# Mixer block: recurrence, window and memory attention, gated merge, routed experts

A Trainium2 kernel in Tile, and a series of changes to it. Each change is traced through the code, then its result is given.

The kernel projects normalised tokens with split float32r matmuls, runs a two-direction recurrence in units of 128 tokens, and stores intermediate planes in DRAM scratch tiles. The attention loop then takes 24 window items and 16 memory items through the parts listed in `PIPE`, each part at its own lag, while the generators in `side` load the next operands and `group_norm` finishes the recurrence output. Scores, transposes and products go to PSUM banks handed out by `abank`; ScalarE and VectorE move them to SBUF, and the results land as high and low halves in `yh` and `yl`. A gated merge, an output projection with routing, and an expert loop with gathers and accumulating scatters follow. Tile generates the semaphores, and the `bufs` count of each tag bounds how many items may be in flight.

## The kernel

This version passes the check below. Parts that the changes do not touch are left out, as marked.

~~~python
import math
from contextlib import ExitStack
import numpy as np
import concourse.bass as bass
import concourse.tile as tile
from concourse import mybir
from concourse._compat import with_exitstack
import concourse._compat as _compat
def _warn_once_fixed(msg, *args, **kwargs):
    kwargs.pop("level", None)
_compat.warn_once_per_call_stack = _warn_once_fixed
_compat.log.warn_once_per_call_stack = _warn_once_fixed
try:
    import concourse.bass as _b
    _b.log.warn_once_per_call_stack = _warn_once_fixed
except Exception:
    pass
F32 = mybir.dt.float32
F32R = mybir.dt.float32r
I32 = mybir.dt.int32
U32 = mybir.dt.uint32
AF = mybir.ActivationFunctionType
OP = mybir.AluOpType
AX = mybir.AxisListType
PSUM = bass.MemoryType.PSUM
DRAM = bass.MemoryType.DRAM
S = 1024
D = 1024
NM = 256
NE = 16
CAP = 128
FF = 2048
KD = 8
NCH = 2
NT = NCH * 64
NSTEP = S // NT
NB = 12 * NCH
CEXP = math.exp(-0.5)
NEG = -1.0e30
RAWB, SPLB = 14, 4
DGE = 8192
LAG = (9, 9, 9, 3, 3, 3, 2, 2, 1)
WOS = (3, 4, 5, 6)
NRV = 5
GN0 = 2
SCB = 1
WB0, WBK = 2, 4
PIPE = (("out", 5), ("exp", 1), ("recip", 2), ("trans", 3), ("mix", 4), ("score", 0))
NB_ = dict(s=2, tr=2, gn=1, av=1)
PSEQ = "E A | B X | x0 | r0 | s0 o0 x1 | r1 | s1 o1 L | | T"
PRI, XTB = None, 3
# ... lines 52 to 82 left out
_CARR, _CAT = shape_constants()
_SCAN = np.ones((128, S // 64, 65), np.float32)
_SCAN[:, :, 0] = 0.0
NL = S // 64 * 65
_PAR = {}
# ... lines 88 to 123 left out
BOFF = [0, 288, 672, 960]
WSUM = sum(NCOL[t] for t in CTYPE)
def window_bias(rpb, rh, ct):
    cg = (0, 1, 3)[ct]
    r, c = 8 * rh + np.arange(8), 16 * cg + np.arange(16)
# ... lines 129 to 139 left out
def block_kernel(ctx: ExitStack, tc: tile.TileContext, T, out, dbg=None, upto=99):
    nc = tc.nc
    dbg = dbg or {}
    V, A, G, PE, SP = nc.vector, nc.scalar, nc.gpsimd, nc.tensor, nc.sync
    LO, UP = slice(0, 64), slice(64, 128)
    dram = ctx.enter_context(tc.tile_pool(name="dram", bufs=1, space=DRAM))
    def scratch(name, shape):
        if name in dbg:
            return dbg[name]
        t = dram.tile(list(shape), F32, name=name)
        return t
    cp = ctx.enter_context(tc.tile_pool(name="cp", bufs=1))
    cst = cp.tile([128, _CARR.shape[1]], F32, name="cst")
    par = cp.tile([128, T["par"].shape[1]], F32, name="par")
    def C(n):
        return cst[:, _CAT[n][0]:_CAT[n][1]]
    def P_(n, i):
        return par[:, _PAR[n][0] + i:_PAR[n][0] + i + 1]
    ident = C("ident")
    mhalf = cp.tile([128, 16], F32, name="mhalf")
    V.memset(mhalf, -0.5)
    def row_b(name, pool):
        t = pool.tile([128, D], F32, name="grow")
        src = T[name]
        A.dma_start(t, bass.AP(tensor=src.tensor, offset=src.offset, ap=[[0, 128], [1, D]]))
        return t
    pz = [scratch(f"pz{d}", (15, 128, S)) for d in range(2)]
    pl = [scratch(f"pl{d}", (3, 128, NL)) for d in range(2)]
    plat = scratch("plat", (1, 128, S))
    pna = scratch("pna", (9, 128, S))
    pmq = scratch("pmq", (2, 128, S))
    pgt = scratch("pgt", (24, 128, S))
    pkv = scratch("pkv", (4, 128, NM))
    bon = [scratch(f"bon{d}", (3, 128, S)) for d in range(2)]
    yrw = [scratch(f"yrw{d}", (3, 128, S)) for d in range(2)]
    acc = scratch("acc", (S, D))
    h2d = scratch("h2d", (S, D))
    def rinv_of(ss, dst, n, inv_n, eps):
        t = cp.tile([128, 16], F32, name="rinv_t", bufs=2)
        V.tensor_scalar(t[:, :n], ss, inv_n, eps, op0=OP.mult, op1=OP.add)
        G.tensor_tensor(dst, t[:, :n], mhalf[:, :n], op=OP.pow)
    def newton(y, x, t):
        V.tensor_scalar(y.bitcast(I32), x.bitcast(I32), 1, None, op0=OP.logical_shift_right)
        V.tensor_scalar(y.bitcast(I32), y.bitcast(I32), -1, 0x5f3759df, op0=OP.mult, op1=OP.add)
        for _ in range(3):
            V.tensor_mul(t, y, y)
            V.scalar_tensor_tensor(t, t, -0.5, x, op0=OP.mult, op1=OP.mult)
            V.scalar_tensor_tensor(y, t, 1.5, y, op0=OP.add, op1=OP.mult)
    def split(pool, raw, shape, name, bufs, eng=None):
        hi = pool.tile(shape, F32R, name=name + "h", bufs=bufs)
        lo = pool.tile(shape, F32R, name=name + "l", bufs=bufs)
        split_to(hi, lo, raw, eng)
        return hi, lo
    def split_to(hi, lo, src, eng=None):
        if eng:
            eng.tensor_copy(hi, src)
        else:
            A.activation(hi, src, AF.Copy)
        V.tensor_sub(lo, src, hi.bitcast(F32))
    def mm3(out_, k_, K, lh, ll, rh, rl):
        PE.matmul(out_, lh, rh, start=(k_ == 0), stop=False)
        PE.matmul(out_, ll, rh, start=False, stop=False)
        PE.matmul(out_, lh, rl, start=False, stop=(k_ == K - 1))
    pre_ctx = ExitStack()
    pps = pre_ctx.enter_context(tc.tile_pool(name="pps", bufs=1, space=PSUM, reuse_waits="tile"))
    nqx = ExitStack()
    nq = nqx.enter_context(tc.tile_pool(name="nq", bufs=1))
    kq = [nq.tile([128, S], F32, name=n) for n in ("kt0", "q0")]
    pctx = ExitStack()
    pp = pctx.enter_context(tc.tile_pool(name="pp", bufs=1, reuse_waits="tile"))
    def pbank():
        return pps.tile([128, 512], F32, name="acc", bufs=2)
    def norm_T(pool, tps, src, ntile, grow, hi, lo):
        for i in range(ntile):
            with tc.high_priority(PRI):
                xt = pool.tile([128, D], F32, name="xt", bufs=XTB)
                SP.dma_start(xt, src[i * 128:(i + 1) * 128, :])
            sq = pool.tile([128, D], F32, name="sq", bufs=1)
            ss = pool.tile([128, 2], F32, name="ss", bufs=2)
            A.activation(sq, xt, AF.Square, accum_out=ss[:, 0:1])
            rinv_of(ss[:, 0:1], ss[:, 1:2], 1, 1.0 / D, 1e-6)
            h = pool.tile([128, D], F32, name="h", bufs=2)
            V.scalar_tensor_tensor(h, xt, ss[:, 1:2], grow, op0=OP.mult, op1=OP.mult)
            for b in range(2):
                p = tps.tile([128, 512], F32, name="tr", bufs=5)
# ... lines 225 to 228 left out
    def project(rawp, w, j0, j1, rh, rl, n, func, scale, dst):
        for j in range(j0, j1):
            with tc.high_priority(100):
                raw = rawp.tile([128, KD, 128], F32, name="wraw", bufs=3)
                SP.dma_start(raw, w[j])
                wh, wl = split(pp, raw, [128, KD, 128], "w", 2)
            for s0 in range(0, n, 512):
# ... lines 236 to 239 left out
                with tc.high_priority():
                    po = pp.tile([128, 512], F32, name="po", bufs=2)
                    A.activation(po[:, :m], p[:, :m], func, scale=scale)
                SP.dma_start(dst[j - j0][:, s0:s0 + m], po[:, :m])
    hhi = pp.tile([128, KD, S], F32R, name="hhi")
    hlo = pp.tile([128, KD, S], F32R, name="hlo")
    with tc.tile_pool(name="wp", bufs=1, side="right", reuse_waits="tile") as wp:
        with (tc.tile_pool(name="np", bufs=1, side="right", reuse_waits="tile") as npool,
              tc.tile_pool(name="tps", bufs=1, space=PSUM, reuse_waits="tile") as tps):
            mhi = npool.tile([128, KD, NM], F32R, name="mhi")
            mlo = npool.tile([128, KD, NM], F32R, name="mlo")
            gm = npool.tile([128, D], F32, name="gm")
            gx = npool.tile([128, D], F32, name="gx")
# ... lines 253 to 260 left out
        with (tc.tile_pool(name="qp", bufs=1, side="right", reuse_waits="tile") as qp,
              tc.tile_pool(name="qps", bufs=1, space=PSUM, reuse_waits="tile") as qps):
            hw0 = qp.tile([128, 12], F32, name="hw0")
            V.tensor_scalar(hw0, par[:, _PAR["w0"][0]:_PAR["a0"][1]], 0.5, None, op0=OP.mult)
            hka = qp.tile([128, 6], F32, name="hka")
# ... lines 266 to 268 left out
            omu = qp.tile([128, 18], F32, name="omu")
            V.tensor_scalar(omu, par[:, _PAR["mu"][0]:_PAR["mu"][1]], -1.0, 1.0, op0=OP.mult, op1=OP.add)
            omw = qp.tile([128, 2], F32, name="omw")
            V.tensor_scalar(omw, par[:, _PAR["muwa"][0]:_PAR["muwa"][1]], -1.0, 1.0, op0=OP.mult, op1=OP.add)
            ldb = qp.tile([128, 1], F32, name="ldb")
            V.memset(ldb, -0.5 * CEXP)
            bork = qp.tile([128, 3, 128], F32, name="bork")
            for j in range(3):
                V.tensor_scalar(bork[:, j], C("ones128"), P_("rk", j), None, op0=OP.mult)
            lora = qp.tile([128, 2, 384], F32, name="lora")
            A.dma_start(lora, T["lora"])
            scan = qp.tile([128, NL], F32, name="scan")
            A.dma_start(scan, T["scan"])
            def qbank(tag="z", bufs=3):
                return qps.tile([128, 512], F32, name=tag, bufs=bufs)
            halves = (slice(0, 512), slice(512, 1024))
            def row(n, name, bufs):
                with tc.high_priority():
                    raw = wp.tile([128, KD, 128], F32, name="wraw", bufs=3)
                    SP.dma_start(raw, T["wt"][n])
                    wh, wl = split(pp, raw, [128, KD, 128], "w", 2)
                pf = qp.tile([128, S + 2], F32, name=name, bufs=bufs)
# ... lines 291 to 298 left out
            def mixed(d, pf, om, mu, name, bufs):
                cur, sh = (slice(1, S + 1), slice(0, S)) if d == 0 else (slice(S, 0, -1), slice(S + 1, 1, -1))
                m = qp.tile([128, S], F32, name=name, bufs=bufs)
                A.activation(m, pf[:, cur], AF.Copy, scale=om)
                V.scalar_tensor_tensor(m, pf[:, sh], mu, m, op0=OP.mult, op1=OP.add)
                return m
# ... lines 305 to 310 left out
            def lora_out(d, g, j):
                q = (LO, UP)[g]
                t = qp.tile([128, S], F32, name="tw", bufs=2)
# ... lines 314 to 318 left out
            for j in range(3):
                kf = row(5 + j, "pf", PFB)
                K, kk = [], []
                pn = qps.tile([128, 2, 8, 2], F32, name="pn", bufs=1)
                for d in range(2):
                    m = mixed(d, kf, omu[:, d * 9 + 3 + j:d * 9 + 4 + j], P_("mu", d * 9 + 3 + j), f"K{d}", 1)
                    K.append(m)
                    sq = qp.tile([128, S], F32, name="sq", bufs=1)
# ... lines 327 to 329 left out
                rn = qp.tile([128, 3, 32], F32, name="rn", bufs=2)
                V.tensor_scalar(rn[:, 0], pn.rearrange("p d i h -> p (d i h)"), 1e-24, None, op0=OP.max)
                newton(rn[:, 1], rn[:, 0], rn[:, 2])
                for d in range(2):
                    t0 = lora_out(d, 0, j)
                    L = qp.tile([128, S // 64, 65], F32, name="L", bufs=1)
                    V.memset(L[:, :, 0:1], 0.0)
                    A.activation(L[:, :, 1:65], t0.rearrange("p (c t) -> p c t", t=64), AF.Identity, scale=-0.5 * CEXP, bias=ldb)
                    L = L.rearrange("p c t -> p (c t)")
                    V.tensor_tensor_scan(L, scan, L, 0.0, op0=OP.mult, op1=OP.add)
                    SP.dma_start(pl[d][j], L)
                    rb = qp.tile([128, 8, 2, 64], F32, name="rb", bufs=1)
                    A.activation(rb.rearrange("p i h c -> p (i h) c"),
                                 rn[:, 1, 16 * d:16 * d + 16, None].to_broadcast([128, 16, 64]), AF.Copy)
                    kn = qp.tile([128, S], F32, name="kn", bufs=1)
# ... lines 345 to 351 left out
                    uu = qp.tile([128, S], F32, name=f"uu{d}", bufs=1)
# ... lines 353 to 359 left out
                R = []
# ... lines 361 to 365 left out
                for d in range(2):
                    m = mixed(d, vf, omu[:, d * 9 + 6 + j:d * 9 + 7 + j], P_("mu", d * 9 + 6 + j), "VV", 1)
                    SP.dma_start(pz[d][12 + j], m)
                    bo = qp.tile([128, S], F32, name="bo", bufs=1)
# ... lines 370 to 377 left out
    rps = rps_ctx.enter_context(tc.tile_pool(name="rps", bufs=1, space=PSUM, reuse_waits="tile"))
    rctx = ExitStack()
    rp = rctx.enter_context(tc.tile_pool(name="rp", bufs=1, side="right", reuse_waits="tile"))
    def big():
        return rps.tile([128, 3, 2, 2, 64], F32, name="sc", bufs=1)
    def one():
        return rps.tile([128, 3, 128], F32, name="tr", bufs=2)
    def chb():
        return rps.tile([128, 3, 64], F32, name="ch", bufs=2)
    XE, RE = V, None
    nsel = rp.tile([128, 2], F32, name="nsel")
    V.tensor_scalar(nsel, C("hsel"), -1.0, None, op0=OP.mult)
    NU, ARB = 3, 3
    Tbd = []
    for i in range(NU):
        t = rp.tile([128, NCH, 3, 2, 64], F32, name=f"Tbd{i}")
# ... lines 394 to 396 left out
    for i in range(2):
        t = rp.tile([128, NCH, 3, 2, 64], F32, name=f"lob{i}")
# ... lines 399 to 403 left out
    def newG():
        return rp.tile([128, 3, 2, 2, 64], F32, name="Gst", bufs=3)
# ... lines 406 to 411 left out
    def load_unit(u):
        d, s = units[u]
        t0 = s * NT
        ld = rp.tile([128, 3, NCH, 65], F32, name="ld", bufs=2)
        SP.dma_start(ld.rearrange("p j c t -> p j (c t)"), pl[d][:, :, s * NCH * 65:(s + 1) * NCH * 65].rearrange("j p t -> p j t"))
        pt = rp.tile([128, 12, NT], F32, name="pt", bufs=2)
        SP.dma_start(pt, pz[d][0:12, :, t0:t0 + NT].rearrange("j p t -> p j t"))
        XV = rp.tile([128, 3, NCH, 64], F32, name="XV", bufs=NU + 1)
# ... lines 420 to 423 left out
    def prep(u):
# ... lines 425 to 429 left out
        def st_E():
            o["E"] = E = rp.tile([128, 3, NCH, 65], F32, name="E", bufs=1)
            A.activation(E, ld, AF.Exp)
            A.activation(ld, ld, AF.Exp, scale=-1.0)
        def st_A():
            o["pc"] = pc = rp.tile([128, 3, NCH, 1], F32, name="pc", bufs=NU + 1)
            E = o["E"]
            V.tensor_copy(pc, E[:, :, :, 64:65])
            o["AR"] = AR = rp.tile([128, 3, NCH, 2, 2, 64], F32, name="AR", bufs=ARB)
            for h in range(2):
                V.scalar_tensor_tensor(fl(AR[:, :, :, 1, h]), fl(ch(R)), C("hsel")[:, h:h + 1], fl(E[:, :, :, 1:65]), op0=OP.mult, op1=OP.mult)
        def st_B():
            E, AR = o["E"], o["AR"]
            for h in range(2):
                V.scalar_tensor_tensor(fl(AR[:, :, :, 0, h]), fl(ch(kk)), nsel[:, h:h + 1], fl(E[:, :, :, 0:64]), op0=OP.mult, op1=OP.mult)
        def st_X():
            o["XB"] = XB = rp.tile([128, 3, NCH, 2, 64], F32, name="XB", bufs=NU)
# ... lines 447 to 449 left out
            o["LT"] = rp.tile([128, NCH, 3, 64], F32, name="LT", bufs=NU)
            o["LB"] = []
        def st_x(c):
            o["x"] = split(rp, o["XB"][:, :, c].rearrange("p j a t -> p j (a t)"), [128, 3, 128], "xs", SCB, XE)
        def st_r(c):
            o["r"] = split(rp, o["AR"][:, :, c].rearrange("p j a h t -> p j (a h t)"), [128, 3, 256], "rs", SCB, RE)
        def st_s(c):
            sc = big()
            for j in range(3):
                mm3(sc[:, j].rearrange("p a h t -> p (a h t)"), 0, 1, o["x"][0][:, j], o["x"][1][:, j], o["r"][0][:, j], o["r"][1][:, j])
            o["sc"] = sc
        def st_o(c):
# ... lines 462 to 464 left out
            LB = rp.tile([128, 3, 2, 64], F32, name="LB", bufs=2 * ARB)
# ... lines 466 to 469 left out
        def st_L():
            ldr = dram.tile([NB, 32, 32], F32, name="ldr", bufs=2)
            for qi, h, b, q in quad:
                SP.dma_start(ldr.rearrange("(g q) s t -> q s g t", q=4)[qi],
                             o["LT"][q, :, :, 32 * b:32 * b + 32].rearrange("p c j t -> p (c j) t"))
            o["ldr"] = ldr
        def st_T():
            lt = rp.tile([4 * NB, 32, 32], F32, name="blk", bufs=2)
            for e in range(4):
                SP.dma_start(lt[NB * e:NB * e + NB], o["ldr"])
            pre[u] = [(o["XB"], XV), o["pc"], o["AR"], o["LT"], o["LB"], lt]
# ... lines 481 to 489 left out
    def t_inverse(u):
        lt = pre[u][5]
        tt = rp.tile([4 * NB, 8, 32], F32, name="tinv", bufs=1)
        tm = rp.tile([4 * NB, 8, 32], F32, name="tmul", bufs=1)
# ... lines 494 to 501 left out
        tdr = dram.tile([NB, 32, 32], F32, name="tdr", bufs=2)
# ... lines 503 to 510 left out
    def chain(u):
# ... lines 512 to 514 left out
        ysb = rp.tile([128, 3, NT], F32, name="ysb", bufs=2)
# ... lines 516 to 519 left out
        def keys(c):
# ... lines 521 to 527 left out
            bk = rp.tile([128, 3, 128], F32, name="bk", bufs=2)
# ... lines 529 to 533 left out
        def decay(c):
            sp = rp.tile([128, 3, 64], F32, name="sp", bufs=2)
            for h, q in enumerate((LO, UP)):
                V.tensor_mul(sp[q], gs[c][q, :, 0, h, :], pc[q, :, c].to_broadcast([64, 3, 64]))
            return sp
# ... lines 539 to 543 left out
        for c in range(NCH):
# ... lines 545 to 551 left out
            u0s = rp.tile([128, 3, 64], F32, name="u0s", bufs=2)
# ... lines 553 to 559 left out
            u1s = rp.tile([128, 3, 64], F32, name="u0s", bufs=2)
# ... lines 561 to 565 left out
            ws = rp.tile([128, 3, 64], F32, name="u0s", bufs=2)
# ... lines 567 to 591 left out
            else:
                e = NT - 1 - c * 64
                dst = ysb[:, :, e:(e - 64 if e >= 64 else None):-1]
            A.activation(dst, y, AF.Copy)
            yield
        Gst[d] = gs[NCH]
        SP.dma_start(yrw[d][:, :, ta:ta + NT].rearrange("j p t -> p j t"), ysb)
        yield
    def fill_gen():
        jobs = []
        for j0, j1, fn, sc_, dst in ((11, 14, AF.Copy, 0.125, pna[0:3]), (14, 20, AF.Copy, 1.0, pna[3:9]),
                                     (20, 22, AF.Copy, 0.125, pmq), (22, 46, AF.Tanh, 0.5, pgt)):
            jobs += [(j, fn, sc_, dst[j - j0]) for j in range(j0, j1)]
        jobs = jobs[:NFILL]
        raws, ops = {}, {}
        def load(n):
            if n < len(jobs):
                raws[n] = pp.tile([128, KD, 128], F32, name="wraw", bufs=1)
                SP.dma_start(raws[n], T["wt"][jobs[n][0]])
        def prepw(n):
            if n < len(jobs):
                ops[n] = split(pp, raws.pop(n), [128, KD, 128], "w", 2)
        pend = []
        def evac():
            while pend:
                p, n, s0 = pend.pop()
                _, fn, sc_, dst = jobs[n]
                po = pp.tile([128, 512], F32, name="po", bufs=2)
                A.activation(po, p, fn, scale=sc_)
                SP.dma_start(dst[:, s0:s0 + 512], po)
        load(0)
        prepw(0)
        load(1)
        for n in range(len(jobs)):
            wh, wl = ops.pop(n)
            for s0 in (0, 512):
                p = pbank()
                for k in range(KD):
                    for i, (l, r) in enumerate(((wh, hhi), (wl, hhi), (wh, hlo))):
                        PE.matmul(p, l[:, k], r[:, k, s0:s0 + 512], start=(k == 0 and i == 0), stop=(k == KD - 1 and i == 2))
                        if k == 0 and i == 2:
                            evac()
                        if s0 == 0 and k == 6 and i == 0:
                            prepw(n + 1)
                            load(n + 2)
                        yield
                pend.append((p, n, s0))
        evac()
        while True:
            yield
# ... lines 642 to 644 left out
    with tc.manual_schedule():
# ... lines 646 to 652 left out
        for k in range(-2, len(units)):
            gens = []
            if k == len(units) - 3:
                for t, src in zip(kq, (pna[3], pna[0])):
                    SP.dma_start(t, src)
            if k >= 0:
                gens.append(chain(k))
            if 0 <= k + 1 < len(units):
                gens.append(t_inverse(k + 1))
            if k + 2 < len(units):
                gens.append(prep(k + 2))
            while gens:
                gens = [g for g in gens if next(g, 0) is None]
# ... lines 666 to 678 left out
    aps = aps_ctx.enter_context(tc.tile_pool(name="aps", bufs=1, space=PSUM, reuse_waits="tile"))
    ap = yctx.enter_context(tc.tile_pool(name="ap_", bufs=1, side="right", reuse_waits="tile"))
    mqx = ExitStack()
    mp = mqx.enter_context(tc.tile_pool(name="mq", bufs=1, reuse_waits="tile"))
    yh = mp.tile([128, KD, S], F32R, name="yh")
    yl = mp.tile([128, KD, S], F32R, name="yl")
    gqx = ExitStack()
    gq = gqx.enter_context(tc.tile_pool(name="gnp", bufs=1, reuse_waits="tile"))
    def abank(tag):
        return aps.tile([128, 2, 512] if tag == "s" else [128, 512], F32, name=tag, bufs=NB_[tag])
    def group_norm():
        g2 = gq.tile([128, 384], F32, name="g2")
        SP.dma_start(g2, T["g2"])
        lg = gq.tile([128, S], F32, name="lg")
        SP.dma_start(lg, plat[0])
        its = [(t0, j) for t0 in (0, 512) for j in range(3)]
        ld = {}
        def load(n):
            if n < len(its):
                t0, j = its[n]
                ld[n] = []
                for nm, src in (("y0", yrw[0]), ("y1", yrw[1]), ("b0", bon[0]), ("b1", bon[1])):
                    t = gq.tile([128, 512], F32, name=nm, bufs=2)
                    SP.dma_start(t, src[j][:, t0:t0 + 512])
                    ld[n].append(t)
        load(0)
        yield
        for n, (t0, j) in enumerate(its):
            load(n + 1)
            y0, y1, b0, b1 = ld.pop(n)
            G.tensor_tensor(y0, y0, y1, op=OP.add)
            G.tensor_tensor(b0, b0, b1, op=OP.add)
            if n == 0:
                A.activation(lg, lg, AF.Tanh, scale=0.5)
                G.tensor_scalar(lg, lg, 0.5, 0.5, op0=OP.mult, op1=OP.add)
            yield
            yield
            pcb = abank("gn")
            PE.matmul(pcb, C("cent"), y0, start=True, stop=True)
            A.activation(y1, pcb, AF.Copy)
            A.activation(b1, pcb, AF.Square)
            yield
            pn = abank("gn")
            for i in range(4):
                PE.matmul(pn[:, 2 * i:2 * i + 2], b1[:, i * 128:(i + 1) * 128], C("hsel"), start=True, stop=True)
            rn = gq.tile([128, 8], F32, name="grn", bufs=2)
            rinv_of(pn[:, 0:8], rn, 8, 1.0 / 64, 64e-5)
            rb = gq.tile([128, 8, 64], F32, name="grb", bufs=1)
            yield
            yield
            A.activation(rb, rn[:, :, None].to_broadcast([128, 8, 64]), AF.Copy)
            yield
            pb = abank("gn")
            for i in range(4):
                PE.transpose(pb[:, i * 128:(i + 1) * 128], rb[:, 2 * i:2 * i + 2].rearrange("p h t -> p (h t)"), ident)
            V.tensor_mul(y1, y1, pb)
            yield
            A.activation(y1, y1, AF.Identity, bias=P_("lnb", j), scale=P_("lng", j))
            G.tensor_tensor(y1, y1, b0, op=OP.add)
            pg = abank("gn")
            PE.matmul(pg, g2[:, j * 128:(j + 1) * 128], lg[:, t0:t0 + 512], start=True, stop=True)
            yield
            V.tensor_mul(y1, pg, y1)
            yield
            hi = yh[:, 3 + j, t0:t0 + 512]
            A.activation(hi, y1, AF.Copy)
            G.tensor_tensor(yl[:, 3 + j, t0:t0 + 512], y1, hi.bitcast(F32), op=OP.subtract)
    na, bias = {}, {}
    grid = lambda t: t.rearrange("p (r c) -> p r c", c=64)
    def bias_load(m):
        if m < 6:
            bias[m] = ap.tile([128, 2, BOFF[3]], F32, name="bias", bufs=3)
            SP.dma_start(bias[m], T["rpb"][m // 2, m % 2])
    def na_load(j):
        if j == 0:
            kt, q = kq
        else:
            q = ap.tile([128, S], F32, name="q", bufs=2)
            kt = ap.tile([128, S], F32, name="kt", bufs=1)
            SP.dma_start(kt, pna[3 + j])
            SP.dma_start(q, pna[j])
        VC = ap.tile([128, 16 * WSUM], F32, name="VC", bufs=1)
        if j == 0:
            bias_load(0)
        VW = []
        for c0, ct in zip(COL0S, CTYPE):
            at, w = sum(v.shape[1] for v in VW), NCOL[ct]
            VW.append(VC[:, at:at + 16 * w])
            SP.dma_start(VW[-1].rearrange("p (r c) -> p r c", c=w), grid(pna[6 + j])[:, :, c0:c0 + w])
        qb = [ap.tile([128, 2, 4, 128], F32R, name=f"qb{v}", bufs=2) for v in "hl"]
        KT = [ap.tile([128, S], F32R, name=f"KT{v}", bufs=2) for v in "hl"]
        na[j] = [KT, qb]
        yield
        yield
        for v in (slice(0, 512), slice(512, 1024)):
            A.activation(KT[0][:, v], kt[:, v], AF.Copy)
            (G if j else V).tensor_tensor(KT[1][:, v], kt[:, v], KT[0][:, v].bitcast(F32), op=OP.subtract)
            yield
        for rh in range(2):
            hi, lo = (v[:, rh].rearrange("p g (r c) -> p g r c", c=16) for v in qb)
            src = q[:, 512 * rh:512 * rh + 512].rearrange("p (r g c) -> p g r c", r=8, g=4)
            A.activation(hi, src, AF.Copy)
            (G if j else V).tensor_tensor(lo, src, hi.bitcast(F32), op=OP.subtract)
            yield
        VT = ap.tile([128, 4, 4, 128], F32, name="VT", bufs=2)
        na[j].append(VT)
        for cg in range(4):
            p = abank("tr")
            w = NCOL[CTYPE[cg]]
            for i in range(4):
                PE.transpose(p[:4 * w, i * 128:(i + 1) * 128], VW[cg][:, 4 * i * w:4 * (i + 1) * w], ident)
            src, dst = p[:4 * w].rearrange("p (i c) -> p i c", i=4), VT[:4 * w, cg]
            if cg % 2:
                V.tensor_copy(dst, src)
            else:
                A.activation(dst, src, AF.Copy)
            if cg % 2:
                yield
    def attention(score_of, trans_of, mix_of, tokens):
        o = {}
        def score():
            o["st"] = ap.tile([128, 8], F32, name="st", bufs=4)
            score_of(o)
        def exp():
            for h in range(2):
                A.activation(o["sb"][h], o["e"][h], AF.Exp, bias=o["st"][:, 2 + h:3 + h], scale=1.0, accum_out=o["st"][:, 4 + h:5 + h])
        def recip():
            V.reciprocal(o["st"][:, 6:8], o["st"][:, 4:6])
            for h in range(2):
                G.tensor_scalar(o["sb"][h], o["sb"][h], o["st"][:, 6 + h:7 + h], None, op0=OP.mult)
        def trans():
            trans_of(o)
        def mix():
            o["av"] = av = abank("av")
            mix_of(o, av)
        def out():
            y = tokens(o["av"][:, 0:128])
            A.activation(tokens(yh), y, AF.Copy)
            V.tensor_sub(tokens(yl), y, tokens(yh).bitcast(F32))
        return locals()
    def na_item(j, g):
        rh, cg = g // 4, g % 4
        w = NCOL[CTYPE[cg]]
        r0, c0 = 4 * rh, COL0S[cg]
        n, m = NROW * w, 4 * w
        b0 = BOFF[CTYPE[cg]]
        def tokens(y):
            if y.ndim == 2:
                return y.rearrange("p (r c) -> p r c", c=16)
            return grid(y[:, j])[:, 8 * rh:8 * rh + 8, 16 * cg:16 * cg + 16]
        def score(o):
            KT, qb = na[j][:2]
            s, st = abank("s"), o["st"]
            for i, (a, b) in enumerate(((0, 0), (1, 0), (0, 1))):
                for h, q in enumerate((LO, UP)):
                    PE.matmul(s[:, h, :n], qb[a][q, rh, cg], grid(KT[b][q])[:, r0:r0 + NROW, c0:c0 + w], start=(i == 0), stop=(i == 2))
            sb = ap.tile([128, 2, 384], F32, name="sb", bufs=4)
            o["e"] = o["sb"] = [sb[:, h, :n] for h in range(2)]
            for h in range(2):
                V.tensor_tensor_reduce(out=sb[:, h, :n], in0=s[:, h, :n], in1=bias[2 * j + rh][:, h, b0:b0 + n],
                                       scale=1.0, scalar=-3.0e38, op0=OP.add, op1=OP.max, accum_out=st[:, h:h + 1])
            V.tensor_scalar(st[:, 2:4], st[:, 0:2], -1.0, None, op0=OP.mult)
        def trans(o):
            o["pt"] = pt = ap.tile([128, 2, 384], F32, name="pt", bufs=3)
            for h in range(2):
                p = abank("tr")
                for k in range(3):
                    PE.transpose(p[:m, k * 128:(k + 1) * 128], o["sb"][h][:, k * m:(k + 1) * m], ident)
                if h:
                    V.tensor_copy(pt[:m, h], p[:m, :384])
                else:
                    A.activation(pt[:m, h], p[:m, :384], AF.Copy)
        def mix(o, av):
            for k in range(3):
                for h, q in enumerate((LO, UP)):
                    PE.matmul(av[q, 0:128], na[j][2][:m, cg, rh + k, 64 * h:64 * h + 64], o["pt"][:m, h, k * 128:(k + 1) * 128],
                              start=(k == 0), stop=(k == 2))
        return attention(score, trans, mix, tokens)
    kb = [ap.tile([128, 2, NM], F32R, name=f"kb{v}") for v in "hl"]
    qm, vms = [], []
    def mem_load():
        kv = ap.tile([128, S], F32, name="kt", bufs=1).rearrange("p (j m) -> p j m", j=4)
        SP.dma_start(kv, pkv.rearrange("j p t -> p j t"))
        raw = [ap.tile([128, S], F32, name="q", bufs=2) for _ in range(2)]
        for j in range(2):
            SP.dma_start(raw[j], pmq[j])
        yield
        yield
        A.activation(kb[0], kv[:, 0:2], AF.Copy)
        G.tensor_tensor(kb[1], kv[:, 0:2], kb[0].bitcast(F32), op=OP.subtract)
        yield
        vm = ap.tile([128, 4, 4, 128], F32, name="VT", bufs=2)[:, 0].rearrange("p (m a) t -> p m (a t)", m=2)
        vms.append(vm)
        for j in range(2):
            qm.append([ap.tile([128, 2, 4, 128], F32R, name=f"qb{v}", bufs=2).rearrange("p a g t -> p (a g t)") for v in "hl"])
            for v in (slice(0, 512), slice(512, 1024)):
                A.activation(qm[j][0][:, v], raw[j][:, v], AF.Copy)
                G.tensor_tensor(qm[j][1][:, v], raw[j][:, v], qm[j][0][:, v].bitcast(F32), op=OP.subtract)
                yield
            if j == 0:
                for m in range(2):
                    p = abank("tr")
                    for i in range(2):
                        PE.transpose(p[:, i * 128:(i + 1) * 128], kv[:, 2 + i, m * 128:(m + 1) * 128], ident)
                    V.tensor_copy(vm[:, m], p[:, :256])
                    yield
                yield
    def mem_item(j, i):
        ts = slice(i * 128, (i + 1) * 128)
        def tokens(y):
            return y if y.ndim == 2 else y[:, 6 + j, ts]
        def score(o):
            s, st = abank("s"), o["st"]
            for i_, (a, b) in enumerate(((0, 0), (1, 0), (0, 1))):
                for h, q in enumerate((LO, UP)):
                    PE.matmul(s[:, h, :NM], qm[j][a][q, ts], kb[b][q, j], start=(i_ == 0), stop=(i_ == 2))
            V.tensor_reduce(st[:, 0:2], s[:, :, :NM], axis=AX.X, op=OP.max)
            V.tensor_scalar(st[:, 2:4], st[:, 0:2], -1.0, None, op0=OP.mult)
            sb = ap.tile([128, 2, 384], F32, name="sb", bufs=4)
            o["e"], o["sb"] = ([t[:, h, :NM] for h in range(2)] for t in (s, sb))
        def trans(o):
            o["pt"] = pt = ap.tile([128, 2, 384], F32, name="pt", bufs=3)
            p = abank("tr")
            for h in range(2):
                for m in range(2):
                    PE.transpose(p[:, (2 * h + m) * 128:(2 * h + m + 1) * 128], o["sb"][h][:, m * 128:(m + 1) * 128], ident)
            V.tensor_copy(pt[:, :, :NM], p.rearrange("p (h m) -> p h m", h=2))
        def mix(o, av):
            for m in range(2):
                for h, q in enumerate((LO, UP)):
                    PE.matmul(av[q, 0:128], vms[0][:, m, (2 * j + h) * 64:(2 * j + h + 1) * 64],
                              o["pt"][:, h, m * 128:(m + 1) * 128], start=(m == 0), stop=(m == 1))
        return attention(score, trans, mix, tokens)
    with tc.manual_schedule():
        for _ in na_load(0):
            pass
        for m in (1, 2):
            bias_load(m)
        items = [(na_item, j, g) for j in range(3) for g in range(8)] + [(mem_item, j, i) for j in range(2) for i in range(8)]
        side = {0: na_load(1), 8: na_load(2), 16: mem_load()}
        gn = group_norm()
        live, extra = {}, []
        for n in range(len(items) + 6):
            if n in side:
                extra.append(side[n])
            if n < len(items):
                f, a, b = items[n]
                live[n] = f(a, b)
            for part, lag in PIPE:
                if n - lag in live:
                    live[n - lag][part]()
            live.pop(n - 5, None)
            if n in (3, 7, 11):
                bias_load(n // 4 + 3)
            extra = [g for g in extra if next(g, 0) is None]
            if n >= GN0:
# ... lines 935 to 942 left out
    wbp = mqx.enter_context(tc.tile_pool(name="wbp", bufs=1, reuse_waits="tile"))
    def wbr(dt_):
        with tc.high_priority():
            raw = wbp.tile([128, KD, 128], F32, name="wraw", bufs=2)
# ... lines 947 to 949 left out
        w = [wbp.tile([128, KD, 128], F32R, name=f"w{v}", bufs=2) for v in "hl"]
# ... lines 951 to 954 left out
    mps = mctx.enter_context(tc.tile_pool(name="mps", bufs=1, space=PSUM, reuse_waits="tile"))
    rawp = ctx.enter_context(tc.tile_pool(name="rawp", bufs=1, side="right", reuse_waits="tile"))
    wo0 = [[rawp.tile([128, 4, 512], F32R, name=f"raw{2 * v + b}") for b in range(2)] for v in range(2)]
    gs = [[[rawp.tile([128, 4, 512], F32R, name=f"raw{4 + 4 * t + 2 * v + b}") for b in range(2)] for v in range(2)]
          for t in range(2)]
    def mbank(tag="acc", bufs=4):
        return mps.tile([128, 512], F32, name=tag, bufs=bufs)
    def wout_half(n, stage, hs, k0=0, k1=KD):
        for k in range(k0, k1, 2):
            raw = stage.tile([128, KD, 128], F32, name="wraw", bufs=2).rearrange("p (k j) c -> p k (j c)", k=2)
            SP.dma_start(raw, T["wout"][n][:, k:k + 2])
            split_to(*(h[k // 4][:, k % 4:k % 4 + 2] for h in hs), raw)
        return hs
    with tc.tile_pool(name="mt", bufs=1, side="right", reuse_waits="tile") as mt:
        wq = [None, None]
        for dt_ in range(KD):
            wh, wl = wbr(dt_)
            for t0 in range(0, S, 512):
                gt = mt.tile([128, 3, 512], F32, name="gt", bufs=2)
                with tc.high_priority():
                    SP.dma_start(gt, pgt.rearrange("(b d) p t -> d p b t", b=3)[dt_][:, :, t0:t0 + 512])
                m = mt.tile([128, 512], F32, name="m", bufs=1)
                for b, (k0, n) in enumerate(((0, 3), (6, 2), (3, 3))):
# ... lines 978 to 983 left out
                    else:
                        w = mt.tile([128, 512], F32, name="u", bufs=2)
# ... lines 986 to 989 left out
                V.scalar_tensor_tensor(gl, m, 0.5, gh.bitcast(F32),
                                       op0=OP.mult, op1=OP.subtract)
            if dt_ == 4:
                wq[0] = wout_half(0, wbp, wo0)
    mqx.close()
    nqx.close()
    nraw = [0]
    def rawt():
        n = nraw[0] % RAWB
        nraw[0] += 1
        return rest.pop(n, None) or (rawp if n < 12 else rawq).tile([128, 2048], F32, name=f"raw{n}")
    def fetch(n, e, f, b):
        raw = rawt()
        SP.dma_start(raw, T[n][e, f, b].rearrange("p a c -> p (a c)"))
        return raw
# ... lines 1005 to 1007 left out
    tvT = cp.tile([128, NE], F32, name="tvT")
    idx = cp.tile([128, NE], I32, name="idx")
    lv = ctx.enter_context(tc.tile_pool(name="lv", bufs=1, reuse_waits="tile"))
    PH = 32 + NE
    half = [slice(0, NE), slice(32, PH)]
    tops = lv.tile([128, D], F32, name="xe")[:PH, 0:6 * CAP].rearrange("p (a c) -> p a c", a=6)
    tv, tf, ti, tb = tops[:, 0], tops[:, 1], tops[:, 2].bitcast(U32), tops[:NE, 3:6]
    aff = lv.tile([128, D], F32, name="ye")
    affT, affw = (aff[:PH, b * (S // 2):(b + 1) * (S // 2)] for b in range(2))
    G.memset(affT, 0.0)
    with tc.tile_pool(name="tp", bufs=1, reuse_waits="tile") as tp:
        grow = row_b("gffn", tp)
        wr = tp.tile([128, KD, NE], F32, name="wr")
        SP.dma_start(wr, T["wr"])
        hb = [tp.tile([128, D], F32, name=f"h{i}") for i in range(3)]
        tp.tile([128, 512], F32, name="sq", bufs=2)
        tp.tile([128, 4, 128], F32, name="hT", bufs=3)
        tp.tile([128, KD, 128], F32, name="wraw", bufs=2)
        x2 = [tp.tile([128, D], F32, name=f"x2{i}") for i in range(8)]
        for i in range(8):
            SP.dma_start(x2[i], T["x"][i * 128:(i + 1) * 128, :])
        wq[1] = [[tp.tile([128, 4, 512], F32R, name=f"wo1{v}{b}") for b in range(2)] for v in "hl"]
        wrg = tp.tile([128, KD, NE], F32, name="wrg")
        V.tensor_tensor(wrg, wr, par[:, _PAR["gffn"][0]:_PAR["gffn"][1], None].to_broadcast([128, KD, NE]), op=OP.mult)
        ss = tp.tile([128, 8, 4], F32, name="ss")
        pl = mps.tile([128, 8, NE], F32, name="pl", bufs=1)
        aft, hs = {}, []
        def mm(s_, p, k0, k1):
            n, i = s_ // 8, s_ % 8
            for k in range(k0, k1):
                gh, gl = (v[k // 4][:, k % 4, i % 4 * 128:(i % 4 + 1) * 128] for v in gs[i // 4])
                mm3(p, k, KD, gh, gl,
                    wq[n][0][k // 4][:, k % 4], wq[n][1][k // 4][:, k % 4])
        def add(s_, p):
            n, i = s_ // 8, s_ % 8
            xt = x2[i][:, n * 512:(n + 1) * 512]
            V.tensor_add(xt, p, xt)
            if n:
                SP.dma_start(acc[i * 128:(i + 1) * 128, :], x2[i])
        def transposed(s_):
# ... lines 1048 to 1051 left out
            hT = tp.tile([128, 4, 128], F32, name="hT", bufs=3)
            A.activation(hT.rearrange("p k t -> p (k t)"), p, AF.Copy)
            aft[s_] = hT
            sq = tp.tile([128, 512], F32, name="sq", bufs=2)
# ... lines 1056 to 1060 left out
        def logits(s_):
# ... lines 1062 to 1066 left out
            if n:
                st = tp.tile([128, 4], F32, name="st", bufs=2)
                af = tp.tile([128, NE], F32, name="af", bufs=2)
# ... lines 1070 to 1073 left out
        def affinity(i):
            af, st = aft[i]
            V.reciprocal(st[:, 3:4], st[:, 2:3])
            V.tensor_scalar(af, af, st[:, 3:4], None, op0=OP.mult)
        def by_expert(i):
            pa = mps.tile([NE, 128], F32, name="pa", bufs=1)
            PE.transpose(pa, aft.pop(i)[0], ident)
            V.tensor_copy(affT[half[i // 4], i % 4 * 128:(i % 4 + 1) * 128], pa)
        def normalise(i):
            h = hb[i] if i < 3 else tp.tile([128, D], F32, name=f"h{i % 3}")
# ... lines 1084 to 1121 left out
    rawq = ctx.enter_context(tc.tile_pool(name="rawq", bufs=1, side="right", reuse_waits="tile"))
    rest.update((n, rawq.tile([128, 2048], F32, name=f"raw{n}")) for n in range(12, RAWB))
    epx = ExitStack()
    ep = epx.enter_context(tc.tile_pool(name="ep", bufs=1, reuse_waits="tile"))
    for n in ("xh", "xl"):
        ep.tile([128, KD, 128], F32R, name=n, bufs=2)
    ep.tile([128, 512], F32, name="sg", bufs=2)
    for n in ("ah", "al"):
        ep.tile([128, 4, 128], F32R, name=n, bufs=1)
    def piece(n, e, f, b, eng=V):
        raw = first.pop((n, e, f, b), None) or fetch(n, e, f, b)
        hi = ep.tile([128, 2048], F32R, name="ewh", bufs=SPLB)
        lo = ep.tile([128, 2048], F32R, name="ewl", bufs=SPLB)
        A.activation(hi, raw, AF.Copy)
        eng.tensor_tensor(lo, raw, hi.bitcast(F32), op=OP.subtract)
        return hi, lo
# ... lines 1138 to 1178 left out
    with tc.tile_pool(name="eps", bufs=1, space=PSUM, reuse_waits="tile") as ps, tc.manual_schedule():
        def bank(tag, bufs):
            return ps.tile([128, 512], F32, name=tag, bufs=bufs)
# ... lines 1182 to 1189 left out
        def hi_of(n):
            if n < len(seq) and seq[n] not in his:
                his[seq[n]] = hi = ep.tile([128, 2048], F32R, name="ewh", bufs=SPLB)
                A.activation(hi, raws[seq[n]], AF.Copy)
        def lo_of(n):
            if n < len(seq) and seq[n] not in los:
                los[seq[n]] = lo = ep.tile([128, 2048], F32R, name="ewl", bufs=SPLB)
                V.tensor_sub(lo, raws.pop(seq[n]), his[seq[n]].bitcast(F32))
            load(n + RAWB)
        def gather(e):
            xe = lv.tile([128, D], F32, name="xe")
            G.indirect_dma_start(out=xe, out_offset=None, in_=h2d[:, :],
                                 in_offset=bass.IndirectOffsetOnAxis(ap=idx[:, e:e + 1], axis=0))
            xin[e] = xe, *(ep.tile([128, KD, 128], F32R, name=v, bufs=2) for v in ("xh", "xl"))
# ... lines 1204 to 1229 left out
        def scaled(e, py):
            ye = lv.tile([128, D], F32, name="ye")
            A.activation(ye[:, 0:512], py[0], AF.Copy, scale=tvT[:, e:e + 1])
            V.tensor_scalar(ye[:, 512:D], py[1], tvT[:, e:e + 1], None, op0=OP.mult)
            G.indirect_dma_start(out=acc[:, :], out_offset=bass.IndirectOffsetOnAxis(ap=idx[:, e:e + 1], axis=0),
                                 in_=ye, in_offset=None, compute_op=OP.add)
        def gain():
            t = lv.tile([128, D], F32, name="xe")
            A.dma_start(t, bass.AP(tensor=T["gfin"].tensor, offset=T["gfin"].offset, ap=[[0, 128], [1, D]]))
            return t
        def final_norm(t):
            ss = ep.tile([128, 2], F32, name="ss", bufs=4)
            A.activation(t[:, D:], t[:, 0:D], AF.Square, accum_out=ss[:, 0:1])
            rinv_of(ss[:, 0:1], ss[:, 1:2], 1, 1.0 / D, 1e-6)
            V.scalar_tensor_tensor(t[:, D:], t[:, 0:D], ss[:, 1:2], grow, op0=OP.mult, op1=OP.mult)
            return t[:, D:]
        stores = []
        def finish(n):
            for _ in range(n):
                i = len(stores)
                stores.append(SP.dma_start(out[0, i * 128:(i + 1) * 128, :], final_norm(ts[i])))
# ... lines 1251 to 1259 left out
        for s_ in range(steps + 1):
# ... lines 1261 to 1266 left out
            if s_:
# ... lines 1268 to 1270 left out
                a = [ep.tile([128, 4, 128], F32R, name=n, bufs=1) for n in ("ah", "al")]
# ... lines 1272 to 1274 left out
            if s_ < steps:
# ... lines 1276 to 1279 left out
                sg = ep.tile([128, 512], F32, name="sg", bufs=2)
# ... lines 1281 to 1325 left out
        for v in stores:
            tc.add_manual_dep(fix.ins, v.ins.name, mybir.DependencyInfo(mybir.DependencyClass.Sync, mybir.DependencyReason.DATA),
                              reason="rows of the last expert are written again")
    epx.close()
_NAMES = ['x', 'mem', 'norm_mix_g', 'norm_mem_g', 'w_in', 'na_rpb', 'rw_mu_rkv', 'rw_mu_w', 'rw_mu_a', 'rw_w0', 'rw_w2',
# ... lines 1331 to 1333 left out
def kernel(**inputs):
# ... lines 1335 to 1340 left out
    for name, a in lay({k: inputs[k] for k in _NAMES}).items():
        arrays[f"in_{name}_dram"] = a
        T[name] = nc.dram_tensor(f"in_{name}_dram", a.shape, _mybir.dt.from_np(a.dtype), kind="ExternalInput").ap()
    out = nc.dram_tensor("out_0_dram", (1, S, D), _mybir.dt.float32, kind="ExternalOutput").ap()
# ... lines 1345 to 1349 left out
~~~

## The check

Each version is built for the chip and then run in the instruction-level simulator with its race detector on. The run must end, and the outputs must be finite and agree with the reference within bounds. A version can fail by a data race (a PSUM bank conflict among them), a semaphore race, a deadlock, NaN or inf, wrong values, a read of memory that it has not written, or a refusal by the build. The simulator fills memory that was never written with NaN and refuses most reads of bytes that still belong to an earlier tile. Tile gives a tile its slot at its first write; tiles of one tag take their slots in the order in which the code first writes them, while other ready work may be reordered; a deadlock over slots is found when the kernel is built.

## Change 1, to the kernel above

~~~diff
--- before.py
+++ after.py
@@ -45,7 +45,7 @@
 GN0 = 2
 SCB = 1
 WB0, WBK = 2, 4
-PIPE = (("out", 5), ("exp", 1), ("recip", 2), ("trans", 3), ("mix", 4), ("score", 0))
+PIPE = (("out", 4), ("exp", 1), ("recip", 2), ("score", 0), ("trans", 2), ("mix", 3))
 NB_ = dict(s=2, tr=2, gn=1, av=1)
 PSEQ = "E A | B X | x0 | r0 | s0 o0 x1 | r1 | s1 o1 L | | T"
 PRI, XTB = None, 3
@@ -202,9 +202,6 @@
         PE.matmul(out_, lh, rl, start=False, stop=(k_ == K - 1))
     pre_ctx = ExitStack()
     pps = pre_ctx.enter_context(tc.tile_pool(name="pps", bufs=1, space=PSUM, reuse_waits="tile"))
-    nqx = ExitStack()
-    nq = nqx.enter_context(tc.tile_pool(name="nq", bufs=1))
-    kq = [nq.tile([128, S], F32, name=n) for n in ("kt0", "q0")]
     pctx = ExitStack()
     pp = pctx.enter_context(tc.tile_pool(name="pp", bufs=1, reuse_waits="tile"))
     def pbank():
@@ -652,9 +649,6 @@
         rows = done = PRE
         for k in range(-2, len(units)):
             gens = []
-            if k == len(units) - 3:
-                for t, src in zip(kq, (pna[3], pna[0])):
-                    SP.dma_start(t, src)
             if k >= 0:
                 gens.append(chain(k))
             if 0 <= k + 1 < len(units):
@@ -750,14 +744,11 @@
             bias[m] = ap.tile([128, 2, BOFF[3]], F32, name="bias", bufs=3)
             SP.dma_start(bias[m], T["rpb"][m // 2, m % 2])
     def na_load(j):
-        if j == 0:
-            kt, q = kq
-        else:
-            q = ap.tile([128, S], F32, name="q", bufs=2)
-            kt = ap.tile([128, S], F32, name="kt", bufs=1)
-            SP.dma_start(kt, pna[3 + j])
-            SP.dma_start(q, pna[j])
+        q = ap.tile([128, S], F32, name="q", bufs=2)
+        kt = ap.tile([128, S], F32, name="kt", bufs=1)
         VC = ap.tile([128, 16 * WSUM], F32, name="VC", bufs=1)
+        SP.dma_start(kt, pna[3 + j])
+        SP.dma_start(q, pna[j])
         if j == 0:
             bias_load(0)
         VW = []
@@ -804,17 +795,21 @@
                 A.activation(o["sb"][h], o["e"][h], AF.Exp, bias=o["st"][:, 2 + h:3 + h], scale=1.0, accum_out=o["st"][:, 4 + h:5 + h])
         def recip():
             V.reciprocal(o["st"][:, 6:8], o["st"][:, 4:6])
-            for h in range(2):
-                G.tensor_scalar(o["sb"][h], o["sb"][h], o["st"][:, 6 + h:7 + h], None, op0=OP.mult)
+            o["rb"] = rb = ap.tile([128, 2, 64], F32, name="rb", bufs=2)
+            G.tensor_copy(rb, o["st"][:, 6:8, None].to_broadcast([128, 2, 64]))
         def trans():
             trans_of(o)
         def mix():
             o["av"] = av = abank("av")
             mix_of(o, av)
+            PE.transpose(av[:, 128:256], o["rb"].rearrange("p h c -> p (h c)"), ident)
+            A.activation(o["rb"].rearrange("p h c -> p (h c)"), av[:, 128:256], AF.Copy)
         def out():
-            y = tokens(o["av"][:, 0:128])
+            y = ap.tile([128, 128], F32, name="y", bufs=3)
+            V.tensor_mul(y, o["av"][:, 0:128], o["rb"].rearrange("p h c -> p (h c)"))
+            y = tokens(y)
             A.activation(tokens(yh), y, AF.Copy)
-            V.tensor_sub(tokens(yl), y, tokens(yh).bitcast(F32))
+            G.tensor_tensor(tokens(yl), y, tokens(yh).bitcast(F32), op=OP.subtract)
         return locals()
     def na_item(j, g):
         rh, cg = g // 4, g % 4
@@ -918,7 +913,7 @@
         side = {0: na_load(1), 8: na_load(2), 16: mem_load()}
         gn = group_norm()
         live, extra = {}, []
-        for n in range(len(items) + 6):
+        for n in range(len(items) + 5):
             if n in side:
                 extra.append(side[n])
             if n < len(items):
@@ -927,7 +922,7 @@
             for part, lag in PIPE:
                 if n - lag in live:
                     live[n - lag][part]()
-            live.pop(n - 5, None)
+            live.pop(n - 4, None)
             if n in (3, 7, 11):
                 bias_load(n // 4 + 3)
             extra = [g for g in extra if next(g, 0) is None]
@@ -992,7 +987,6 @@
             if dt_ == 4:
                 wq[0] = wout_half(0, wbp, wo0)
     mqx.close()
-    nqx.close()
     nraw = [0]
     def rawt():
         n = nraw[0] % RAWB
~~~

This change normalises attention after `mix` instead of before `trans`, using a reciprocal tile `rb` transposed through `av`, shortens the longest lag in `PIPE` to four and drops the early loads into `kq`. Two things are to be checked: whether the two slots of `rb` cover every item between `recip` and `out`, and whether the transpose into `av[:, 128:256]` leaves the finished sums in `av[:, 0:128]` intact.

`rb` has `bufs=2`. In trip n `PIPE` calls `out` for item n-4, `exp` for n-1, `recip` for n-2, `score` for n, `trans` for n-2 and `mix` for n-3. The last read of item n-4's `rb` is the `V.tensor_mul` in `out`, printed before `recip` first writes item n-2's. Only items n-3 and n-2 then hold a slot, so two cover the span.

`av` is one bank. `mix_of` closes its sums in columns 0 to 127 with `stop` before the transpose writes columns 128 to 255. The Trainium skill's PSUM page says that a `first_mm` write clears has_written bits over its bank and quadrants, and leaves the data; nothing accumulates into 0:128 afterwards, so the sums stay. Row 64h+c of the transpose holds head h's reciprocal per token, which matches `av`'s rows.

`out` of n-4 also precedes `mix` of n-3, so one `av` slot suffices. Item 39's `out` falls in trip 43 of trips 0 to 44, before `live.pop(n - 4, None)`.

Verdict: it passes the check.

Result: the version passed the check.

## Change 2, on top of change 1

~~~diff
--- before.py
+++ after.py
@@ -802,14 +802,10 @@
         def mix():
             o["av"] = av = abank("av")
             mix_of(o, av)
-            PE.transpose(av[:, 128:256], o["rb"].rearrange("p h c -> p (h c)"), ident)
-            A.activation(o["rb"].rearrange("p h c -> p (h c)"), av[:, 128:256], AF.Copy)
         def out():
-            y = ap.tile([128, 128], F32, name="y", bufs=3)
-            V.tensor_mul(y, o["av"][:, 0:128], o["rb"].rearrange("p h c -> p (h c)"))
-            y = tokens(y)
+            y = tokens(o["av"][:, 0:128])
             A.activation(tokens(yh), y, AF.Copy)
-            G.tensor_tensor(tokens(yl), y, tokens(yh).bitcast(F32), op=OP.subtract)
+            V.tensor_sub(tokens(yl), y, tokens(yh).bitcast(F32))
         return locals()
     def na_item(j, g):
         rh, cg = g // 4, g % 4
~~~

This change removes the transpose of `rb` and the multiplication by it, so that `out` takes `av[:, 0:128]` directly, while `recip` still fills `rb`. Two things are to be checked: whether the values written to `yh` and `yl` are divided by the softmax sums, and whether the slots of `rb` are released for later items when nothing reads them.

`exp` fills `o["sb"]` with the exponentials of the score minus its maximum and leaves their sums in `st[:, 4:6]`. `recip` forms the reciprocals in `st[:, 6:8]` and copies them into `rb`; it does not touch `o["sb"]`. `trans` transposes those raw exponentials, and `mix` multiplies them with the values into `av[:, 0:128]`. `out` then copies `y = tokens(o["av"][:, 0:128])` into `yh`, and its remainder into `yl`. No line between `exp` and these writes multiplies by a reciprocal.

The largest exponential of a row is 1, so its sum lies between 1 and the number of keys, 256 for a memory item. Each attention output is therefore too large by its own sum, a factor that differs per token and head.

`rb` has one accessor left, the `G.tensor_copy` in `recip`. Its tile is released after that write, so item n-2 finds item n-4's slot free and nothing blocks. The kernel ends with finite numbers, but the attention blocks of `yh` and `yl` hold numerators only.

Verdict: it gives wrong values.

Result: the version gave wrong values.

~~~text
output 0 (1, 1024, 1024): relative error 1.223e-01 (under 2e-2 is asked for); farthest at (0, 889, 662): 31.056217193603516 for 0.69749915599823
~~~

## Change 3, on top of change 1

~~~diff
--- before.py
+++ after.py
@@ -756,9 +756,10 @@
             at, w = sum(v.shape[1] for v in VW), NCOL[ct]
             VW.append(VC[:, at:at + 16 * w])
             SP.dma_start(VW[-1].rearrange("p (r c) -> p r c", c=w), grid(pna[6 + j])[:, :, c0:c0 + w])
+        VT = ap.tile([128, 4, 4, 128], F32, name="VT", bufs=2)
         qb = [ap.tile([128, 2, 4, 128], F32R, name=f"qb{v}", bufs=2) for v in "hl"]
         KT = [ap.tile([128, S], F32R, name=f"KT{v}", bufs=2) for v in "hl"]
-        na[j] = [KT, qb]
+        na[j] = KT, qb, VT
         yield
         yield
         for v in (slice(0, 512), slice(512, 1024)):
@@ -771,8 +772,6 @@
             A.activation(hi, src, AF.Copy)
             (G if j else V).tensor_tensor(lo, src, hi.bitcast(F32), op=OP.subtract)
             yield
-        VT = ap.tile([128, 4, 4, 128], F32, name="VT", bufs=2)
-        na[j].append(VT)
         for cg in range(4):
             p = abank("tr")
             w = NCOL[CTYPE[cg]]
@@ -812,6 +811,7 @@
             G.tensor_tensor(tokens(yl), y, tokens(yh).bitcast(F32), op=OP.subtract)
         return locals()
     def na_item(j, g):
+        KT, qb, VT = na[j]
         rh, cg = g // 4, g % 4
         w = NCOL[CTYPE[cg]]
         r0, c0 = 4 * rh, COL0S[cg]
@@ -822,7 +822,6 @@
                 return y.rearrange("p (r c) -> p r c", c=16)
             return grid(y[:, j])[:, 8 * rh:8 * rh + 8, 16 * cg:16 * cg + 16]
         def score(o):
-            KT, qb = na[j][:2]
             s, st = abank("s"), o["st"]
             for i, (a, b) in enumerate(((0, 0), (1, 0), (0, 1))):
                 for h, q in enumerate((LO, UP)):
@@ -846,38 +845,36 @@
         def mix(o, av):
             for k in range(3):
                 for h, q in enumerate((LO, UP)):
-                    PE.matmul(av[q, 0:128], na[j][2][:m, cg, rh + k, 64 * h:64 * h + 64], o["pt"][:m, h, k * 128:(k + 1) * 128],
+                    PE.matmul(av[q, 0:128], VT[:m, cg, rh + k, 64 * h:64 * h + 64], o["pt"][:m, h, k * 128:(k + 1) * 128],
                               start=(k == 0), stop=(k == 2))
         return attention(score, trans, mix, tokens)
     kb = [ap.tile([128, 2, NM], F32R, name=f"kb{v}") for v in "hl"]
     qm, vms = [], []
     def mem_load():
         kv = ap.tile([128, S], F32, name="kt", bufs=1).rearrange("p (j m) -> p j m", j=4)
+        vms.append(ap.tile([128, 4, 4, 128], F32, name="VT", bufs=2)[:, 0].rearrange("p (m a) t -> p m (a t)", m=2))
         SP.dma_start(kv, pkv.rearrange("j p t -> p j t"))
         raw = [ap.tile([128, S], F32, name="q", bufs=2) for _ in range(2)]
         for j in range(2):
             SP.dma_start(raw[j], pmq[j])
+            qm.append([ap.tile([128, 2, 4, 128], F32R, name=f"qb{v}", bufs=2).rearrange("p a g t -> p (a g t)") for v in "hl"])
         yield
         yield
         A.activation(kb[0], kv[:, 0:2], AF.Copy)
         G.tensor_tensor(kb[1], kv[:, 0:2], kb[0].bitcast(F32), op=OP.subtract)
         yield
-        vm = ap.tile([128, 4, 4, 128], F32, name="VT", bufs=2)[:, 0].rearrange("p (m a) t -> p m (a t)", m=2)
-        vms.append(vm)
         for j in range(2):
-            qm.append([ap.tile([128, 2, 4, 128], F32R, name=f"qb{v}", bufs=2).rearrange("p a g t -> p (a g t)") for v in "hl"])
             for v in (slice(0, 512), slice(512, 1024)):
                 A.activation(qm[j][0][:, v], raw[j][:, v], AF.Copy)
                 G.tensor_tensor(qm[j][1][:, v], raw[j][:, v], qm[j][0][:, v].bitcast(F32), op=OP.subtract)
-                yield
-            if j == 0:
-                for m in range(2):
-                    p = abank("tr")
-                    for i in range(2):
-                        PE.transpose(p[:, i * 128:(i + 1) * 128], kv[:, 2 + i, m * 128:(m + 1) * 128], ident)
-                    V.tensor_copy(vm[:, m], p[:, :256])
+                if j == 0 or v.start:
                     yield
-                yield
+        for m in range(2):
+            p = abank("tr")
+            for j in range(2):
+                PE.transpose(p[:, j * 128:(j + 1) * 128], kv[:, 2 + j, m * 128:(m + 1) * 128], ident)
+            V.tensor_copy(vms[0][:, m], p[:, :256])
+            yield
     def mem_item(j, i):
         ts = slice(i * 128, (i + 1) * 128)
         def tokens(y):
~~~

This change requests the `VT` tiles and the `qb` tiles of `mem_load` earlier, captures `KT`, `qb` and `VT` when `na_item` is called, and reorders the copies, transposes and yields of `mem_load`. Two things are to be checked: whether `vms[0]` is written before the first memory item's `mix` reads it, and whether the first write to `qm[1]` comes after the last `score` that reads the `qb` slot it takes.

`mem_load` enters at trip 16 and ends its first three steps in trips 16 to 18. It writes `qm[0]` in 19 and 20. `if j == 0 or v.start:` skips one yield, so both halves of `qm[1]` fall in 21; `vms[0]` follows in 22 and 23. Item 24's `mix` is in trip 27, so that order is right.

Tag `qbh` has two slots. `qm[0]` takes the one free after item 15; `na_load(2)`'s tile holds the other until item 23's `score` in trip 23. Taking `tc.manual_schedule()` to keep each engine's written order, ScalarE stops at `A.activation(qm[j][0][:, v], raw[j][:, v], AF.Copy)` for j=1.

In trip 22 item 20's `trans` fills both `tr` banks, unless a step of `group_norm`, whose calls are left out, stops TensorE behind ScalarE sooner. `A.activation(pt[:m, h], p[:m, :384], AF.Copy)` stands behind the stopped write. Its bank stays held, while `V.tensor_copy(pt[:m, h], p[:m, :384])` can still write its half of `pt` and free the other. But `group_norm`'s `A.activation(b1, pcb, AF.Square)` of trip 21 also stands behind the stopped write, TensorE waits in trip 22 at the `pn` matmuls that read `b1`, and item 23's score matmuls stand behind them. They alone can free the `qbh` slot: the circle closes.

Verdict: it deadlocks.

Result: the version deadlocked.

~~~text
DeadlockException: Deadlock detected!
Tile qbh_9608 (needed by I-9871, InstActivation from kernel.py::868) is waiting for a slot of tag 'qbh' (without tag= or offset=, a tile's tag is its name) of pool 'ap_' (bufs=2); all of that tag's slots are held by qbh_9169, qbh_9605.
If the tiles on a line above must be live at the same time, raise bufs= for their tag or give some of them another tag.
  line 1336, in kernel: with _tile.TileContext(nc) as tc:
~~~

## Change 4, on top of change 1

~~~diff
--- before.py
+++ after.py
@@ -45,7 +45,7 @@
 GN0 = 2
 SCB = 1
 WB0, WBK = 2, 4
-PIPE = (("out", 4), ("exp", 1), ("recip", 2), ("score", 0), ("trans", 2), ("mix", 3))
+PIPE = (("out", 4), ("exp", 1), ("recip", 2), ("trans", 2), ("mix", 3), ("score", 0))
 NB_ = dict(s=2, tr=2, gn=1, av=1)
 PSEQ = "E A | B X | x0 | r0 | s0 o0 x1 | r1 | s1 o1 L | | T"
 PRI, XTB = None, 3
@@ -166,7 +166,8 @@
     pz = [scratch(f"pz{d}", (15, 128, S)) for d in range(2)]
     pl = [scratch(f"pl{d}", (3, 128, NL)) for d in range(2)]
     plat = scratch("plat", (1, 128, S))
-    pna = scratch("pna", (9, 128, S))
+    pna = scratch("pna", (6, 128, S))
+    pvc = scratch("pvc", (3, 128, 16 * WSUM))
     pmq = scratch("pmq", (2, 128, S))
     pgt = scratch("pgt", (24, 128, S))
     pkv = scratch("pkv", (4, 128, NM))
@@ -202,6 +203,9 @@
         PE.matmul(out_, lh, rl, start=False, stop=(k_ == K - 1))
     pre_ctx = ExitStack()
     pps = pre_ctx.enter_context(tc.tile_pool(name="pps", bufs=1, space=PSUM, reuse_waits="tile"))
+    nqx = ExitStack()
+    nq = nqx.enter_context(tc.tile_pool(name="nq", bufs=1))
+    kt0 = [nq.tile([128, S], F32R, name=f"KT{v}") for v in "hl"]
     pctx = ExitStack()
     pp = pctx.enter_context(tc.tile_pool(name="pp", bufs=1, reuse_waits="tile"))
     def pbank():
@@ -596,7 +600,7 @@
         yield
     def fill_gen():
         jobs = []
-        for j0, j1, fn, sc_, dst in ((11, 14, AF.Copy, 0.125, pna[0:3]), (14, 20, AF.Copy, 1.0, pna[3:9]),
+        for j0, j1, fn, sc_, dst in ((11, 14, AF.Copy, 0.125, pna[0:3]), (14, 17, AF.Copy, 1.0, pna[3:6]), (17, 20, AF.Copy, 1.0, pvc),
                                      (20, 22, AF.Copy, 0.125, pmq), (22, 46, AF.Tanh, 0.5, pgt)):
             jobs += [(j, fn, sc_, dst[j - j0]) for j in range(j0, j1)]
         jobs = jobs[:NFILL]
@@ -613,6 +617,20 @@
             while pend:
                 p, n, s0 = pend.pop()
                 _, fn, sc_, dst = jobs[n]
+                if n == 3:
+                    split_to(*(t[:, s0:s0 + 512] for t in kt0), p)
+                    continue
+                if 6 <= n < 9:
+                    at = 0
+                    for cg in range(4):
+                        w = NCOL[CTYPE[cg]]
+                        if cg % 2 == 0:
+                            po, a0 = pp.tile([128, 512], F32, name="po", bufs=2), 0
+                        A.activation(po[:, a0:a0 + 8 * w].rearrange("p (r c) -> p r c", c=w),
+                                     p.rearrange("p (r c) -> p r c", c=64)[:, :, COL0S[cg]:COL0S[cg] + w], AF.Copy)
+                        SP.dma_start(pvc[n - 6][:, at + s0 // 64 * w:at + (s0 // 64 + 8) * w], po[:, a0:a0 + 8 * w])
+                        at, a0 = at + 16 * w, 8 * w
+                    continue
                 po = pp.tile([128, 512], F32, name="po", bufs=2)
                 A.activation(po, p, fn, scale=sc_)
                 SP.dma_start(dst[:, s0:s0 + 512], po)
@@ -745,26 +763,29 @@
             SP.dma_start(bias[m], T["rpb"][m // 2, m % 2])
     def na_load(j):
         q = ap.tile([128, S], F32, name="q", bufs=2)
-        kt = ap.tile([128, S], F32, name="kt", bufs=1)
         VC = ap.tile([128, 16 * WSUM], F32, name="VC", bufs=1)
-        SP.dma_start(kt, pna[3 + j])
-        SP.dma_start(q, pna[j])
-        if j == 0:
-            bias_load(0)
+        qb = [ap.tile([128, 2, 4, 128], F32R, name=f"qb{v}", bufs=2) for v in "hl"]
+        KT = kt0 if j == 0 else [(ap if j == 1 else nq).tile([128, S], F32R, name=f"KT{v}") for v in "hl"]
+        na[j] = [KT, qb]
+        for rh in range(2):
+            SP.dma_start(q[:, 512 * rh:512 * rh + 512], pna[j][:, 512 * rh:512 * rh + 512])
+            if j == 0 and rh == 0:
+                bias_load(0)
+        if j:
+            kt = ap.tile([128, S], F32, name="kt", bufs=1)
+            SP.dma_start(kt, pna[3 + j])
+        SP.dma_start(VC, pvc[j])
         VW = []
         for c0, ct in zip(COL0S, CTYPE):
             at, w = sum(v.shape[1] for v in VW), NCOL[ct]
             VW.append(VC[:, at:at + 16 * w])
-            SP.dma_start(VW[-1].rearrange("p (r c) -> p r c", c=w), grid(pna[6 + j])[:, :, c0:c0 + w])
-        qb = [ap.tile([128, 2, 4, 128], F32R, name=f"qb{v}", bufs=2) for v in "hl"]
-        KT = [ap.tile([128, S], F32R, name=f"KT{v}", bufs=2) for v in "hl"]
-        na[j] = [KT, qb]
-        yield
-        yield
-        for v in (slice(0, 512), slice(512, 1024)):
-            A.activation(KT[0][:, v], kt[:, v], AF.Copy)
-            (G if j else V).tensor_tensor(KT[1][:, v], kt[:, v], KT[0][:, v].bitcast(F32), op=OP.subtract)
-            yield
+        if j:
+            yield
+            yield
+            for v in (slice(0, 512), slice(512, 1024)):
+                A.activation(KT[0][:, v], kt[:, v], AF.Copy)
+                G.tensor_tensor(KT[1][:, v], kt[:, v], KT[0][:, v].bitcast(F32), op=OP.subtract)
+                yield
         for rh in range(2):
             hi, lo = (v[:, rh].rearrange("p g (r c) -> p g r c", c=16) for v in qb)
             src = q[:, 512 * rh:512 * rh + 512].rearrange("p (r g c) -> p g r c", r=8, g=4)
@@ -795,18 +816,20 @@
                 A.activation(o["sb"][h], o["e"][h], AF.Exp, bias=o["st"][:, 2 + h:3 + h], scale=1.0, accum_out=o["st"][:, 4 + h:5 + h])
         def recip():
             V.reciprocal(o["st"][:, 6:8], o["st"][:, 4:6])
-            o["rb"] = rb = ap.tile([128, 2, 64], F32, name="rb", bufs=2)
-            G.tensor_copy(rb, o["st"][:, 6:8, None].to_broadcast([128, 2, 64]))
+            for h in range(2):
+                G.tensor_scalar(o["sb"][h], o["sb"][h], o["st"][:, 6 + h:7 + h], None, op0=OP.mult)
         def trans():
             trans_of(o)
         def mix():
             o["av"] = av = abank("av")
             mix_of(o, av)
-            PE.transpose(av[:, 128:256], o["rb"].rearrange("p h c -> p (h c)"), ident)
-            A.activation(o["rb"].rearrange("p h c -> p (h c)"), av[:, 128:256], AF.Copy)
+            for h, q in enumerate((LO, UP)):
+                PE.matmul(av[q, 128:256], o["st"][:, 6 + h:7 + h].to_broadcast([128, 64]), ident, start=True, stop=True)
+            o["rb"] = rb = ap.tile([128, 128], F32, name="rb", bufs=2)
+            A.activation(rb, av[:, 128:256], AF.Copy)
         def out():
             y = ap.tile([128, 128], F32, name="y", bufs=3)
-            V.tensor_mul(y, o["av"][:, 0:128], o["rb"].rearrange("p h c -> p (h c)"))
+            V.tensor_mul(y, o["av"][:, 0:128], o["rb"])
             y = tokens(y)
             A.activation(tokens(yh), y, AF.Copy)
             G.tensor_tensor(tokens(yl), y, tokens(yh).bitcast(F32), op=OP.subtract)
@@ -987,6 +1010,7 @@
             if dt_ == 4:
                 wq[0] = wout_half(0, wbp, wo0)
     mqx.close()
+    nqx.close()
     nraw = [0]
     def rawt():
         n = nraw[0] % RAWB
~~~

This change builds the first `KT` pair during `fill_gen`, stores the values pre-windowed in `pvc`, scales `sb` in `recip`, and forms `rb` by matmul in `mix`. Two things are to be checked: whether each attention output is multiplied by its reciprocal sum exactly once across `recip`, `mix` and `out`, and whether `kt0` is fully read before `na_load(2)` writes its `nq` slots.

`recip` computes `st[:, 6:8]` and then runs `G.tensor_scalar(o["sb"][h], o["sb"][h], o["st"][:, 6 + h:7 + h], None, op0=OP.mult)`, so the exponentials are already divided by their sum. `trans` transposes that scaled `sb`, and `mix_of` puts the finished softmax average into `av[:, 0:128]`. `mix` next multiplies the broadcast `st[:, 6 + h:7 + h]` with `ident`, which places the same reciprocal of each token in the 64 rows of head h, and copies it to `rb`. `out` forms `V.tensor_mul(y, o["av"][:, 0:128], o["rb"])`. The reciprocal thus enters twice, and each output is the numerator over the square of its sum. A sum is at least 1, since the largest exponential is 1, so outputs shrink by a factor that differs per token and head.

`kt0` is read by the `score` of items 0 to 7, in trips 0 to 7. `na_load(2)` enters after trip 8's parts and passes two yields, so its first `KT` write falls in trip 10. The single `nq` slots of `KTh` and `KTl` are free by then. The fault is in the values of `yh` and `yl` alone.

Verdict: it gives wrong values.

Result: the version gave wrong values.

~~~text
output 0 (1, 1024, 1024): relative error 7.205e-02 (under 2e-2 is asked for); farthest at (0, 68, 1015): -1.9272934198379517 for -18.156078338623047
~~~
